# A change to a kernel

A Trainium2 kernel in raw Bass. Each change is traced through the code before it is run; then its result is given, and at the end why.

## The inputs

From the reference program:

~~~python
D_MODEL = 1024
BATCH = 1
SEQ = 256
DEPTH = 1
CHUNK = 64
D_MIX = D_MODEL
GM_GROUPS = 8
GM_GROUP_DIM = 64
GM_WIDTH = GM_GROUPS * GM_GROUP_DIM
GM_BLOCK = 128
DN_HEADS = 4
DN_HEAD_DIM = 128
DN_WIDTH = DN_HEADS * DN_HEAD_DIM
DN_CONV = 4
D_IN = 2 * GM_WIDTH + 4 * DN_WIDTH + 2 * DN_HEADS
D_FF = 2816
EPS = 1e-6
DEPTH_2 = 2
HEAD_DIM = 64
FOX_HEADS = 8
FOX_WIDTH = FOX_HEADS * HEAD_DIM
POOL_GROUPS = 4
POOL_WINDOWS = (2, 4, 8, 16)
POOL_WIDTH = D_MODEL - FOX_WIDTH
POOL_GROUP_DIM = POOL_WIDTH // POOL_GROUPS
Q_BLOCK = 128
IN_COLS = 4 * FOX_WIDTH + FOX_HEADS + POOL_WIDTH
SPLITS = (FOX_WIDTH, 2 * FOX_WIDTH, 3 * FOX_WIDTH, 4 * FOX_WIDTH, 4 * FOX_WIDTH + FOX_HEADS)
RWKV_HEADS = D_MODEL // HEAD_DIM
DECAY_LORA = 64
AAA_LORA = 64
MV_LORA = 32
GATE_LORA = 160
D_FF_2 = -(-(8 * D_MODEL) // (3 * 256)) * 256
RMS_EPS = 1e-6
GN_EPS = 64e-5
N_EVEN = (DEPTH_2 + 1) // 2
N_ODD = DEPTH_2 // 2
_drawn_inputs = setup_inputs
def setup_inputs(seed=0):
    out = dict(first_inputs(seed))
    for name, value in second_inputs(seed + 1).items():
        if name != "x":
            out[name + "_2"] = value
    return out
def setup_inputs(seed=0):
    import zlib
    import numpy as np
    out = dict(_drawn_inputs(seed))
    spreads = {}
    factors = {'gm_ln_b': 6.432,
     'hy_q_gain_2': 4.054,
     'hy_k_gain_2': 4.273,
     'rw_k_k_2': 6.054,
     'rw_ln_b_2': 6.831}
    for name, (base, spread) in spreads.items():
        noise = np.random.default_rng([zlib.crc32(name.encode()), seed]).standard_normal(out[name].shape)
        drawn = base * np.exp(spread * noise) if base else spread * noise
        out[name] = __import__('jax').numpy.asarray(drawn.astype(out[name].dtype))
    for name, factor in factors.items():
        out[name] = (out[name] * factor).astype(out[name].dtype)
    return out
~~~

## The kernel

This version passes the check below. Parts that the changes do not touch are left out, as marked.

~~~python
from contextlib import ExitStack
import numpy as np
import concourse.bass as bass
from concourse import mybir
P = 128
TOK = 256
TT = TOK // P
D = 1024
KT = D // P
FF = 2816
GROUPS = FF // 256
CHUNK_COLS = 2048
RAW = 3
SPLIT = 3
# ... lines 15 to 19 left out
AX_X = mybir.AxisListType.X
# ... lines 21 to 25 left out
def stream_plan(stages):
    names = []
    for s in stages:
        if s[0] == "ffn":
            names += ffn_chunks(s[1])
        if s[0] == "mix1":
            names += [("w_in", 0, j) for j in MIX1_ORDER] + [("w_out", 0, j) for j in range(4)]
        if s[0] == "fox":
            names += [("hy_w_in", 0, j) for j in FOX_ORDER] + [("hy_w_out", 0, j) for j in range(4)]
# ... lines 35 to 42 stand in the diff
STAGES = [("ffn", 0), ("mix1", 0), ("ffn", 1), ("rms", 0), ("fox", 0), ("ffn", 2), ("rwkv", 0), ("ffn", 3)]
def col_chunk(w, c0, n=256):
    part = w[:, c0:c0 + n]
    if part.shape[1] < 256:
        part = np.concatenate([part, np.zeros((w.shape[0], 256 - part.shape[1]), w.dtype)], 1)
    return part.reshape(KT, P, 256).transpose(1, 0, 2).reshape(P, CHUNK_COLS)
def row_chunk(w, g):
    return w[g * 256:(g + 1) * 256].reshape(2, P, D).transpose(1, 0, 2).reshape(P, CHUNK_COLS)
def lay_out_chunk(name, a):
    kind, f, j = name
    ffn = {0: ("ffn1_w_gate", "ffn1_w_up", "ffn1_w_down", 0), 1: ("ffn2_w_gate", "ffn2_w_up", "ffn2_w_down", 0),
           2: ("ffn_w_gate_2", "ffn_w_up_2", "ffn_w_down_2", 0), 3: ("ffn_w_gate_2", "ffn_w_up_2", "ffn_w_down_2", 1)}
    if kind in ("gate", "up", "down"):
# ... lines 56 to 93 left out
    cols, at = [], {}
    n = 0
    for name, m in parts.items():
        at[name] = n
# ... lines 98 to 114 left out
CONSTS, CONST_AT = shape_constants()
# ... lines 116 to 118 left out
VEC_AT = {}
# ... lines 120 to 135 left out
def build(nc, stream, consts, vectors, x_in, rows, kept_x, out):
    names = stream_plan(STAGES)
    CH = {name: c for c, name in enumerate(names)}
    NCH = len(names)
    ctx = ExitStack()
    with ctx:
# ... lines 142 to 145 left out
        raw = sb("raw", [P, RAW, CHUNK_COLS])
        whi = sb("whi", [P, SPLIT, CHUNK_COLS], F32R)
        wlo = sb("wlo", [P, SPLIT, CHUNK_COLS], F32R)
        hhi = sb("hhi", [P, KT, TOK], F32R)
        hlo = sb("hlo", [P, KT, TOK], F32R)
# ... lines 151 to 153 left out
        con = sb("con", [P, CONSTS.shape[1]])
        vec = sb("vec", [P, VEC_COLS])
        stat = sb("stat", [P, 64])
        ARENA = 23360
        arena = sb("arena", [P, ARENA])
        psum = ctx.enter_context(nc.psum_tensor("psum", [P, 8, 512], F32))
        def const(name, n=P):
            return con[:, CONST_AT[name]:CONST_AT[name] + n]
# ... lines 162 to 170 left out
        xn = area(0, TT, D)
        junk = area(2048, TT, D)
        sg = area(4096, 2, 512)
        act = area(5120, 2, 512)
        S = {}
        def s(name):
            if name not in S:
                S[name] = sem(name)
            return S[name]
        raw_loaded = [sem(f"raw_loaded{i}") for i in range(RAW)]
# ... lines 181 to 184 left out
        x_ready = S["x_ready"]
        high_made, low_made, chunk_used = S["high_made"], S["low_made"], S["chunk_used"]
# ... lines 187 to 196 left out
        def high(eng, c, i=None):
            loaded, used, slot = 16 * (c // RAW + 1), c - SPLIT + 1, c % SPLIT
# ... lines 199 to 203 left out
        for k_, st_ in enumerate(STAGES):
# ... lines 205 to 207 left out
        norm_of, last_use, n = {}, {}, 0
        for st in STAGES:
# ... lines 210 to 212 left out
        firsts = [CH.get(("gate", st[1], 0)) for st in STAGES]
        class Highs:
            def __init__(self, eng):
                self.eng, self.next = eng, 0
            def upto(self, c):
                while self.next <= min(c, NCH - 1):
                    high(self.eng, self.next)
                    self.next += 1
        def three_passes(out, w_hi, w_lo, h_hi, h_lo, weights_stand, start, stop):
            if weights_stand:
                nc.tensor.matmul(out, w_hi, h_hi, start=start, stop=False)
                nc.tensor.matmul(out, w_hi, h_lo, start=False, stop=False)
                return nc.tensor.matmul(out, w_lo, h_hi, start=False, stop=stop)
# ... lines 226 to 258 stand in the diff
            for b in range(4):
                eng.wait_ge(S["turned"], 4 * n + b + 1)
                for k in (2 * b, 2 * b + 1):
# ... lines 262 to 273 stand in the diff
                    eng.wait_ge(S["h_high"], 8 * n + 2 * b + 2)
                    ins = nc.vector.scalar_tensor_tensor(
                        out=hlo[:, k, :], in0=psum[:, b, (k % 2) * 256:(k % 2) * 256 + 256],
                        scalar=vec[:, gain + k:gain + k + 1], in1=hhi[:, k, :].bitcast(F32),
                        op0=ALU.mult, op1=ALU.subtract)
                    ins.then_inc(S["h_low"], 1)
            eng.wait_ge(S["h_low"], 8 * n + 8)
            nc.vector.tensor_copy(stat[:, 6:7], stat[:, 5:6]).then_inc(S["rms_scale"], 1)
        def norm_tensor(eng, n):
            for b in range(4):
                if n:
                    eng.wait_ge(S["h_low"], 8 * n)
                for k in (2 * b, 2 * b + 1):
                    for m in range(TT):
                        eng.wait_ge(S["rows_scaled"], 2 * n + m + 1)
                        at = (k % 2) * 256 + m * P
                        mm = nc.tensor.transpose(psum[:, b, at:at + P], xn[:, m, k * P:(k + 1) * P], const("ident"))
                mm.then_inc(S["turned"], 1)
# ... lines 292 to 304 stand in the diff
                    eng.wait_ge(act_low, GROUPS * f + more(g + 1, 2))
                    for m in range(TT):
                        for half in range(2):
                            for j in range(2):
                                t = (slice(None), b, j, slice(m * P, m * P + P))
# ... lines 310 to 322 stand in the diff
            with eng.Fori(0, (GROUPS - 3) // 2) as i:
                group(c0 + 8, 3, i=i)
                group(c0 + 11, 4, i=i)
            step("down", c0 + 32, GROUPS - 1, stop=True)
        def ffn_scalar(eng, f, highs):
            silu_done, act_high, product = s("ffn_silu_done"), s("ffn_act_high"), s("ffn_product")
            c0 = CH[("gate", f, 0)]
            def silu(c, g, i=None):
                more = lambda v, k: v if i is None else v + k * i
                eng.wait_ge(chunk_used, more(c + 1, 6))
# ... lines 333 to 371 left out
        def ffn_vector(eng, f, factor):
            silu_done, act_high, act_low = s("ffn_silu_done"), s("ffn_act_high"), s("ffn_act_low")
            product = s("ffn_product")
            c0 = CH[("gate", f, 0)]
            def group(c, g, i=None):
# ... lines 377 to 379 left out
                eng.wait_ge(chunk_used, more(c + 2, 6))
# ... lines 381 to 385 left out
                nc.vector.tensor_tensor(flat(alo), act[:, b, :], flat(ahi).bitcast(F32), ALU.subtract)\
                    .then_inc(act_low, 1)
            group(c0, 0)
            group(c0 + 2, 1)
            group(c0 + 5, 2)
# ... lines 391 to 399 stand in the diff
        LEVELS = (2, 4, 8, 16, 32)
        for n_ in ("inv_start", "inv_turned", "inv_copied", "inv_x", "inv_masked", "inv_summed", "inv_updated"):
            s(n_)
        INV = {k: S[k] for k in S if k.startswith("inv_")}
        def inverse_start(steps, LT, TTr, op):
            for g in range(2):
                steps(nc.vector.tensor_tensor(TTr[g], LT[g], four(const("level1")), ALU.mult))
                nc.vector.tensor_tensor(TTr[g], four(const("ident")), TTr[g], op).then_inc(INV["inv_start"], 1)
# ... lines 408 to 425 left out
                    mm = nc.tensor.transpose(bank4(2 * g)[:, h, :], TTr[g][:, h, :], const("ident"))
# ... lines 427 to 449 left out
        def bank2(b):
            return psum[:, b, :].rearrange("p (a n) -> p a n", a=2)
# ... lines 452 to 459 left out
        def project(eng, name, form, **kw):
            c, q = CH[name], PROJ[name]
            eng.wait_ge(low_made, c + 1)
            if q >= 2:
                eng.wait_ge(bank_read[6 + q % 2], q // 2)
            form(c % SPLIT, 6 + q % 2, **kw).then_inc(chunk_used, 1)
        def project_half(eng, name, form, half):
# ... lines 467 to 471 left out
            if half == 1:
                mm.then_inc(chunk_used, 1)
        def projected(eng, name):
            eng.wait_ge(chunk_used, CH[name] + 1)
        def read(ins, name):
            return ins.then_inc(bank_read[proj_bank(name)], 1)
        def add_out(eng, kind):
            for j in range(4):
                name = (kind, 0, j)
# ... lines 481 to 488 stand in the diff
                if j < 2:
# ... lines 490 to 496 stand in the diff
        Dm = [area(0 + 512 * g, 4, P) for g in range(2)]
        LTm = [area(1024 + 512 * g, 4, P) for g in range(2)]
        ATm = [area(2048 + 512 * g, 4, P) for g in range(2)]
# ... lines 500 to 510 left out
        ws = area(16432, 8, P)
        Om = area(16432, 2, 512)
        lnp = area(17456, 2, 512)
        gbias = area(18480, 4, P)
# ... lines 515 to 520 left out
        dnn = area(22832, P)
        alog = area(22960, 8)
# ... lines 523 to 534 left out
        mh = lambda v: v.rearrange("p (m h) -> p m h", m=2)
        KV_BANKS = (2, 3, 4, 0)
        DLOG_BANKS = (1, 5)
# ... lines 538 to 551 stand in the diff
            eng.wait_ge(s("m1_y"), 1)
            read(nc.scalar.activation(mh(ba_beta), bank2(proj_bank(("w_in", 0, 12)))[:, :, 0:4], ACT.Sigmoid),
                 ("w_in", 0, 12))
            steps(nc.scalar.activation(ba_abs, ba_y, ACT.Abs))
            eng.wait_ge(S["m1_loaded"], 96)
            nc.scalar.activation(ealog, alog[:, 0:4], ACT.Exp).then_inc(s("m1_sp"), 1)
            steps(nc.scalar.activation(ba_abs, ba_abs, ACT.Exp, scale=-1.0))
            nc.scalar.activation(ba_l, ba_abs, ACT.Ln, bias=stat[:, 62:63]).then_inc(s("m1_sp"), 1)
# ... lines 560 to 574 left out
            def root(b, count):
                eng.wait_ge(s("m1_sums"), count)
                nc.scalar.activation(rs[:, 2 * b:2 * b + 2, :], bank2(b), ACT.Sqrt, scale=float(P) if b < 2 else 1.0,
                                     bias=stat[:, 61:62] if b < 2 else stat[:, 63:64]).then_inc(s("m1_root"), 1)
# ... lines 579 to 608 left out
            nc.scalar.activation(lnr[:, 0:2], mv.rearrange("p (m k) -> p m k", m=2)[:, :, 1], ACT.Sqrt,
                                 bias=stat[:, 63:64]).then_inc(s("m1_lnroot"), 1)
            gelu(1, yraw[:, 2:4, :])
            for c in range(4):
# ... lines 613 to 616 left out
                for h in range(4):
                    nc.scalar.activation(OQ[r, h, :], psum[r, 1, h * P:(h + 1) * P], ACT.Copy,
                                         scale=ex[r, c // 2, 0, h:h + 1]).then_inc(s("m1_oq"), 1)
# ... lines 620 to 626 left out
            for m in range(2):
                eng.wait_ge(s("m1_o"), 2 * m + 2)
                nc.scalar.activation(osq[:, m, :], Om[:, m, :], ACT.Square).then_inc(s("m1_osq"), 1)
            eng.wait_ge(s("m1_osum"), 2)
            nc.scalar.activation(ort, osum, ACT.Sqrt, scale=1.0 / P, bias=stat[:, 63:64]).then_inc(s("m1_oroot"), 1)
            eng.wait_ge(s("m1_gated"), 2)
            eng.wait_ge(chunk_used, CH[("w_in", 0, 11)] + 1)
            nc.scalar.activation(hhi[:, 0:4, :], yraw, ACT.Copy).then_inc(s("m1_yhi"), 1)
            for b in range(2):
                eng.wait_ge(s("m1_oturned"), b + 1)
                nc.scalar.activation(hhi[:, 4 + 2 * b:6 + 2 * b, :], bank2(b), ACT.Copy).then_inc(s("m1_yhi"), 1)
# ... lines 638 to 643 stand in the diff
            eng.wait_ge(s("m1_loaded"), 96)
            nc.vector.tensor_tensor(mh(ba_y), bank2(proj_bank(("w_in", 0, 12)))[:, :, 4:8],
                                    alog[:, 4:8].rearrange("p (a h) -> p a h", a=1).broadcast_to((P, 2, 4)), ALU.add)\
# ... lines 647 to 708 left out
                steps(nc.vector.tensor_tensor(Dm[m], Dm[m], four(const("upto")), ALU.mult))
# ... lines 710 to 785 left out
            nc.vector.tensor_tensor(hlo[:, 0:4, :], yraw, hhi[:, 0:4, :].bitcast(F32), ALU.subtract).then_inc(s("m1_ylo"), 1)
            for b in range(2):
                eng.wait_ge(S["m1_yhi"], b + 2)
                nc.vector.tensor_tensor(hlo[:, 4 + 2 * b:6 + 2 * b, :], bank2(b), hhi[:, 4 + 2 * b:6 + 2 * b, :].bitcast(F32),
# ... lines 790 to 808 stand in the diff
            for j in (8, 9):
                project(eng, ("w_in", 0, j), columns_out)
            square_sums(0)
# ... lines 812 to 825 left out
                    mm = nc.tensor.transpose(bank4(KV_BANKS[k])[:, h, :], qkv[:, t0 + h, m * P:(m + 1) * P], const("ident"))
# ... lines 827 to 831 left out
                nc.tensor.matmul(bank4(b), const("upto"), ngB[m], start=True, stop=False)
# ... lines 833 to 900 left out
            for b in range(2):
                for k in range(2):
                    for m in range(2):
# ... lines 904 to 924 stand in the diff
                    xs = x[:, m, half * 512:half * 512 + 512]
                    nc.vector.scalar_tensor_tensor(out=xs, in0=xs, scalar=stat[:, 12 + m:13 + m],
                                                   in1=fin[:, half * 512:half * 512 + 512], op0=ALU.mult, op1=ALU.mult)\
                        .then_inc(x_ready, 1)
# ... lines 929 to 938 left out
        pw = area(14528, 4, P)
# ... lines 940 to 944 left out
        fb, f_y, f_abs, f_l, f_n = (sf[:, 16 * k:16 * k + 16] for k in range(5))
        fmax, fneg = sf[:, 80:104], sf[:, 104:128]
        fsum, frec = sf[:, 128:144], sf[:, 144:160]
        fpart = sf[:, 160:176]
        UNITS = [(0, [p, p + 2, p + 4, p + 6]) for p in range(2)] + \
                [(1, [p + 4 * k, p + 4 * k + 2]) for k in range(2) for p in range(2)]
# ... lines 951 to 960 stand in the diff
                highs.upto(CH[N(j)] + 2)
                projected(eng, N(j))
            highs.upto(CH[N(8)] + 2)
# ... lines 964 to 966 left out
            nc.scalar.activation(f_l, f_abs, ACT.Ln, bias=stat[:, 62:63]).then_inc(s("m2_l"), 1)
            for k, j in enumerate((0, 1, 2, 3)):
                ready(j)
                b = proj_bank(N(j))
                nc.scalar.activation(fqk[:, 2 * k:2 * k + 2, :], bank2(b), ACT.Copy).then_inc(s("m2_qk"), 1)
# ... lines 972 to 975 left out
            for b in range(4):
                eng.wait_ge(s("m2_sums"), b + 1)
                nc.scalar.activation(frs[:, 2 * b:2 * b + 2, :], bank2(b), ACT.Sqrt, scale=1.0 if b < 2 else 1.0 / 64,
                                     bias=stat[:, 60:61] if b < 2 else stat[:, 63:64]).then_inc(s("m2_root"), 1)
# ... lines 980 to 988 left out
            for u, (m, heads) in enumerate(UNITS):
# ... lines 990 to 993 left out
                for k, h in enumerate(heads):
                    nc.scalar.activation(FP[:, u % 2, k * keys:(k + 1) * keys], FL[:, u % 2, k * keys:(k + 1) * keys], ACT.Exp,
                                         bias=fneg[:, 4 * u + k:4 * u + k + 1], accum_out=fsum[:, 8 * m + h:8 * m + h + 1])\
# ... lines 997 to 1002 left out
            for b in range(2):
                eng.wait_ge(s("m2_pooled"), b + 1)
                for g in (2 * b, 2 * b + 1):
                    nc.scalar.activation(hhi[:, 4 + g, :], bank2(b)[:, g % 2, :], ACT.Copy,
                                         scale=vec[:, VEC_AT["pool_scale"] + g:VEC_AT["pool_scale"] + g + 1])\
# ... lines 1008 to 1013 left out
        def fox_vector(eng, st):
# ... lines 1015 to 1082 left out
            for b in range(2):
                eng.wait_ge(s("m2_yhi"), 2 * b + 2)
                for g in (2 * b, 2 * b + 1):
                    nc.vector.scalar_tensor_tensor(out=hlo[:, 4 + g, :], in0=bank2(b)[:, g % 2, :],
                                                   scalar=vec[:, VEC_AT["pool_scale"] + g:VEC_AT["pool_scale"] + g + 1],
                                                   in1=hhi[:, 4 + g, :].bitcast(F32), op0=ALU.mult, op1=ALU.subtract)\
                        .then_inc(s("m2_ylo"), 1)
            for b in range(2):
                eng.wait_ge(s("m2_yhi"), 5 + b)
                nc.vector.tensor_tensor(hlo[:, 2 * b:2 * b + 2, :], bank2(2 + b), hhi[:, 2 * b:2 * b + 2, :].bitcast(F32),
                                        ALU.subtract).then_inc(s("m2_ylo"), 1)
            add_out(eng, "hy_w_out")
# ... lines 1095 to 1103 stand in the diff
            for b in range(4):
                eng.wait_ge(bank_read[proj_bank(N(b))], PROJ[N(b)] // 2 + 1)
                nc.tensor.matmul(psum[:, b, :], const("same64"), fsq[:, 2 * b:2 * b + 2, :], start=True, stop=True)\
# ... lines 1107 to 1144 left out
                    mm = nc.tensor.transpose(bank4(2 + u % 2)[:, k, :], FP[:, u % 2, k * P:(k + 1) * P], const("ident"))
# ... lines 1146 to 1151 left out
            eng.wait_ge(s("m2_loaded"), 32)
# ... lines 1153 to 1158 left out
            for b in range(2):
                for k in range(2):
                    for m in range(2):
# ... lines 1162 to 1168 stand in the diff
        rr = ar[:, 1, :, :]
        kx = area(4096, 8, 256)
        sw = area(6144, 8, 256)
# ... lines 1172 to 1197 left out
        yt = area(0, 8, 256)
# ... lines 1199 to 1203 left out
        V_AT = lambda name, k: vec[:, VEC_AT[name] + k:VEC_AT[name] + k + 1]
# ... lines 1205 to 1211 left out
        def variant_used(eng, v):
            if v in (1, 2, 3):
                eng.wait_ge(s("rw_first"), v)
            if v > 3:
                eng.wait_ge(chunk_used, CH[RW(FIRST_OF[v - 1] + 3)] + 1)
        def counted(eng, name, k, chunk):
            if k < 4:
                eng.wait_ge(s(name), k)
            else:
# ... lines 1221 to 1233 stand in the diff
                eng.wait_ge(S["turned"], 4 * n + b + 1)
                for k in (2 * b, 2 * b + 1):
                    nc.scalar.activation(ht[:, k, 1:257], psum[:, b, (k % 2) * 256:(k % 2) * 256 + 256], ACT.Copy,
                                         scale=V_AT(NORMS[n], k)).then_inc(S["h_high"], 1)
            highs.upto(L0 + 2)
# ... lines 1239 to 1244 left out
            eng.wait_ge(chunk_used, L0)
# ... lines 1246 to 1249 left out
            nc.scalar.activation(lw[64:128, 0, :], psum[64:128, 0, 256:512], ACT.Copy).then_inc(s("rw_lw"), 1)
# ... lines 1251 to 1346 left out
            for b in range(4):
                counted(eng, "rw_out", b + 1, L2)
                for k in (2 * b, 2 * b + 1):
                    nc.scalar.activation(yt[:, k, :], bank2(b % 2)[:, k % 2, :], ACT.Identity, scale=V_AT("ln_w", k),
                                         bias=V_AT("ln_b", k)).then_inc(s("rw_yt"), 1)
# ... lines 1352 to 1354 left out
                nc.scalar.activation(hhi[:, 2 * b:2 * b + 2, :], yt[:, 2 * b:2 * b + 2, :], ACT.Copy).then_inc(s("rw_yhi"), 1)
            for j in range(4):
                highs.upto(CH[("rw_o", 0, j)] + 3)
# ... lines 1358 to 1369 stand in the diff
                eng.wait_ge(S["h_high"], 8 * n + 2 * b + 2)
                for k in (2 * b, 2 * b + 1):
                    nc.vector.tensor_tensor(shifted[:, k, :], ht[:, k, 0:256], ht[:, k, 1:257], ALU.subtract)\
# ... lines 1373 to 1379 stand in the diff
                for k in range(8):
                    mu = VEC_AT["mu"] + 8 * VARIANTS[v] + k
                    nc.vector.scalar_tensor_tensor(out=variant_x[:, k, :], in0=shifted[:, k, :], scalar=vec[:, mu:mu + 1],
                                                   in1=ht[:, k, 1:257], op0=ALU.mult, op1=ALU.add).then_inc(s("rw_mixed"), 1)
# ... lines 1384 to 1393 left out
            nc.vector.tensor_tensor(wa_lo, lw[:, 0, :], wa_hi.bitcast(F32), ALU.subtract).then_inc(s("rw_lwlo"), 1)
# ... lines 1395 to 1463 left out
                        nc.vector.tensor_tensor(LT7[g][:, k, :], bank2(b % 4)[:, :, 0:P], two("before", P), ALU.mult)
                        nc.vector.tensor_tensor(RB[w % 2][g][:, k, :], bank2(b % 4)[:, :, P:2 * P], two("upto", P), ALU.mult)\
# ... lines 1466 to 1516 left out
            next_state(3, 0)
            variance(0)
            centre(1)
# ... lines 1520 to 1535 stand in the diff
            n = norm_of[st]
            norm_tensor(eng, n)
            eng.wait_ge(low_made, L0 + 1)
            def first(v, bank, half, slot, at, width, stride):
# ... lines 1540 to 1547 left out
            first(0, 0, 0, L0 % SPLIT, 0, P, 256).then_inc(s("rw_first"), 1)
            first(1, 0, 1, L0 % SPLIT, 0, P, 256).then_inc(s("rw_first"), 1)
            first(2, 1, 0, L0 % SPLIT, P, P, 256).then_inc(chunk_used, 1)
# ... lines 1551 to 1598 left out
                        mm = nc.tensor.transpose(bank4(4 * m + b)[:, k, :], bkT[m][:, b // 2, 4 * (b % 2) + k, :], const("ident"))
# ... lines 1600 to 1689 left out
            for b in range(4):
# ... lines 1691 to 1697 left out
                for k in range(2):
                    o = bank2(4 + b % 2)[:, k, :]
                    at = (2 * b + k) * P
                    w = (slice(None), L2 % SPLIT, slice(at, at + P))
                    three_passes(o, whi[w], wlo[w], gm_hi, gm_lo, True, True, False)
# ... lines 1703 to 1717 stand in the diff
                    .then_inc(raw_loaded[r], 16)
            with sp.Fori(1, STREAM_STOPS // RAW) as i:
                for r in range(RAW):
                    load(i, r)
            for r in range(RAW):
                if r == STREAM_STOPS % RAW:
                    sp.wait_ge(s("rw_ysum"), 8)
# ... lines 1725 to 1728 left out
            for c in range(NCH // RAW * RAW, NCH):
                sp.wait_ge(low_made, c - 2)
                sp.dma_start(raw[:, c % RAW, :], stream[c]).then_inc(raw_loaded[c % RAW], 16)
            sp.wait_ge(x_ready, 4 * len(STAGES))
            sp.dma_start(out.rearrange("(m p) d -> p m d", p=P), x[:, :, :]).then_inc(S["stored"], 16)
            sp.wait_ge(S["stored"], 16)
        @block.gpsimd
        def _(pool):
            def low(c, i=None):
                slot = c % SPLIT
# ... lines 1739 to 1743 left out
                    low(r, i)
            for c in range(NCH // 3 * 3, NCH):
                low(c)
# ... lines 1747 to 1758 stand in the diff
                if st[0] == "rms":
                    rms_scalar(act_eng, k)
                if st[0] == "fox":
                    fox_scalar(act_eng, highs, st)
                if st[0] == "rwkv":
                    rwkv_scalar(act_eng, highs, st)
        @block.vector
        def _(dve):
            nc.vector.memset(stat[:, 63:64], EPS).then_inc(S["eps_ready"], 1)
            nc.vector.memset(stat[:, 62:63], 1.0).then_inc(S["eps_ready"], 1)
            nc.vector.memset(stat[:, 61:62], P * EPS).then_inc(S["eps_ready"], 1)
            nc.vector.memset(stat[:, 60:61], 64 * EPS).then_inc(S["eps_ready"], 1)
            nc.vector.memset(stat[:, 59:60], 64e-5).then_inc(S["eps_ready"], 1)
            dve.wait_ge(S["x_loaded"], 16)
            dve.wait_ge(S["const_loaded"], 32)
# ... lines 1774 to 1798 left out
def kernel(**inputs):
# ... lines 1800 to 1803 left out
    stream = np.stack([lay_out_chunk(n, a) for n in names])
    rows = {"gm_w_s": a["gm_w_s"][0], "gm_ln_g": a["gm_ln_g"][0], "gm_ln_b": a["gm_ln_b"][0],
# ... lines 1806 to 1808 left out
    rows = {k: np.ascontiguousarray(v) for k, v in rows.items()}
# ... lines 1810 to 1817 left out
~~~

## The check

Each version is built for the chip and then run in the instruction-level simulator with its race detector on. The run must end, and the outputs must be finite and agree with the reference within bounds. A version can fail by a data race, a semaphore race, a deadlock, NaN or inf, wrong values, a read of memory that it has not written, or a refusal by the build. The simulator fills memory that was never written with NaN and refuses most reads of bytes that still belong to an earlier tile.

## Change 1, to the kernel above

~~~diff
--- before.py
+++ after.py
@@ -35,8 +35,8 @@
         if s[0] == "rwkv":
             names += RWKV_ORDER
     return names
-MIX1_ORDER = [12, 6, 7, 4, 5, 8, 9, 2, 3, 0, 1, 10, 11]
-FOX_ORDER = [8, 0, 1, 2, 3, 4, 5, 9, 10, 6, 7]
+MIX1_ORDER = [6, 12, 7, 4, 5, 8, 9, 2, 3, 0, 1, 10, 11]
+FOX_ORDER = [0, 8, 1, 2, 3, 4, 5, 9, 10, 6, 7]
 RWKV_ORDER = [("lora", 0, 0), ("lora", 0, 1)] + [("rw", 0, j) for j in (4, 5, 6, 7, 0, 1, 2, 3, 8, 9, 10, 11)] + \
     [("lora", 0, 2)] + \
     [("rw_o", 0, j) for j in range(4)]
@@ -226,33 +226,69 @@
             nc.tensor.matmul(out, h_hi, w_hi, start=start, stop=False)
             nc.tensor.matmul(out, h_hi, w_lo, start=False, stop=False)
             return nc.tensor.matmul(out, h_lo, w_hi, start=False, stop=stop)
-        def columns_out(slot, bank, hi=hhi, lo=hlo, halves=(0, 1)):
+        def columns_out(slot, bank, hi=hhi, lo=hlo, halves=(0, 1), wait=None):
             for j in halves:
                 for k in range(KT):
+                    if wait and j == 0:
+                        wait(k)
                     w = (slice(None), slot, slice(k * 256 + j * P, k * 256 + j * P + P))
                     mm = three_passes(psum[:, bank, j * 256:(j + 1) * 256], whi[w], wlo[w], hi[:, k, :], lo[:, k, :],
                                       True, k == 0, k == KT - 1)
             return mm
-        def tokens_out(slot, bank, hi=hhi, lo=hlo, n=256, halves=(0, 1)):
+        def tokens_out(slot, bank, hi=hhi, lo=hlo, n=256, halves=(0, 1), order=range(KT), wait=None):
             for m in halves:
-                for k in range(KT):
+                for k in order:
+                    if wait and m == 0:
+                        wait(k)
                     w = (slice(None), slot, slice(k * 256, k * 256 + n))
                     t = (slice(None), k, slice(m * P, m * P + P))
                     mm = three_passes(psum[:, bank, m * 256:m * 256 + n], whi[w], wlo[w], hi[t], lo[t],
-                                      False, k == 0, k == KT - 1)
+                                      False, k == order[0], k == order[-1])
             return mm
         NORMS = ["ffn1_norm", "mix_norm", "ffn2_norm", "mix_norm_2a", "ffn_norm_2a", "mix_norm_2b", "ffn_norm_2b"]
-        def norm_scalar(eng, n, last_use, stage):
+        def pieces(stage):
+            if stage and STAGES[stage - 1][0] in ("mix1", "fox", "rwkv"):
+                return [[(m, slice(j * 256, j * 256 + 256)) for m in range(TT)] for j in range(4)]
+            return [[(m, slice(half * 512, half * 512 + 512))] for m in range(TT) for half in range(2)]
+        SQUARES, SUMS = {}, {}
+        for k_, st_ in enumerate(STAGES):
+            if st_[0] != "rms":
+                n_ = norm_of[st_]
+                ops = sum(len(part) for part in pieces(k_))
+                SQUARES[n_] = SQUARES.get(n_ - 1, 0) + ops
+                SUMS[n_] = ops // TT
+        def mean_squares(eng, n, stage):
+            nc.scalar.activation(stat[:, 40 + n:41 + n], stat[:, 63:64], ACT.Sqrt)
             if n == 0:
                 eng.wait_ge(S["x_loaded"], 16)
             else:
-                eng.wait_ge(x_ready, 4 * stage)
-                eng.wait_ge(S["rms_scale"], 2 * n)
+                eng.wait_ge(S["rms_scale"], 3 * n)
+            at = [16, 20]
+            for i, part in enumerate(pieces(stage)):
+                if n:
+                    eng.wait_ge(x_ready, 4 * (stage - 1) + i + 1)
+                for m, cols in part:
+                    nc.scalar.activation(junk[:, m, cols], x[:, m, cols], ACT.Square, scale=1.0 / 32,
+                                         accum_out=stat[:, at[m]:at[m] + 1]).then_inc(S["rms_squares"], 1)
+                    at[m] += 1
+            eng.wait_ge(S["rms_scale"], 3 * n + 1)
+            nc.scalar.activation(stat[:, 2:4], stat[:, 0:2], ACT.Sqrt, bias=stat[:, 63:64]).then_inc(S["rms_root"], 1)
+        def scaled_rows(eng, n):
+            eng.wait_ge(S["rms_squares"], SQUARES[n])
+            nc.vector.tensor_reduce(stat[:, 0:2], stat[:, 16:24].rearrange("p (m i) -> p m i", m=2)[:, :, 0:SUMS[n]],
+                                    AX_X, ALU.add).then_inc(S["rms_scale"], 1)
+            eng.wait_ge(S["rms_root"], n + 1)
+            nc.vector.reciprocal(stat[:, 4:6], stat[:, 2:4]).then_inc(S["rms_scale"], 1)
+            eng.wait_ge(S["rms_scale"], 3 * n + 2)
             for m in range(TT):
-                nc.scalar.activation(junk[:, m, :], x[:, m, :], ACT.Square, scale=1.0 / 32, accum_out=stat[:, m:m + 1])\
-                    .then_inc(S["rms_squares"], 1)
-            eng.wait_ge(S["rms_squares"], 2 * (n + 1))
-            nc.scalar.activation(stat[:, 2:4], stat[:, 0:2], ACT.Sqrt, bias=stat[:, 63:64]).then_inc(S["rms_root"], 1)
+                nc.vector.tensor_scalar(xn[:, m, :], x[:, m, :], stat[:, 4 + m:5 + m], None, ALU.mult)\
+                    .then_inc(S["rows_scaled"], 1)
+        def norm_scalar(eng, n, last_use, stage, highs=None, load=None):
+            mean_squares(eng, n, stage)
+            if load:
+                load()
+            if n == 0:
+                highs.upto(1)
             if last_use is not None:
                 eng.wait_ge(chunk_used, last_use + 1)
             gain = VEC_AT[NORMS[n]]
@@ -262,12 +298,7 @@
                     nc.scalar.activation(hhi[:, k, :], psum[:, b, (k % 2) * 256:(k % 2) * 256 + 256], ACT.Copy,
                                          scale=vec[:, gain + k:gain + k + 1]).then_inc(S["h_high"], 1)
         def norm_vector(eng, n):
-            eng.wait_ge(S["rms_root"], n + 1)
-            nc.vector.reciprocal(stat[:, 4:6], stat[:, 2:4]).then_inc(S["rms_scale"], 1)
-            eng.wait_ge(S["rms_scale"], 2 * n + 1)
-            for m in range(TT):
-                nc.vector.tensor_scalar(xn[:, m, :], x[:, m, :], stat[:, 4 + m:5 + m], None, ALU.mult)\
-                    .then_inc(S["rows_scaled"], 1)
+            scaled_rows(eng, n)
             gain = VEC_AT[NORMS[n]]
             for b in range(4):
                 for k in (2 * b, 2 * b + 1):
@@ -292,13 +323,13 @@
         def ffn_tensor(eng, f, n):
             product, act_low = s("ffn_product"), s("ffn_act_low")
             c0 = CH[("gate", f, 0)]
-            def step(kind, c, g, start=False, stop=False, i=None):
+            def step(kind, c, g, start=False, stop=False, i=None, wait=None):
                 b, slot, more = g % 2, c % SPLIT, lambda v, k: v if i is None else v + k * i
                 eng.wait_ge(low_made, more(c + 1, 6))
                 if kind == "gate":
                     if g >= 2:
                         eng.wait_ge(product, GROUPS * f + more(g - 1, 2))
-                    columns_out(slot, b).then_inc(chunk_used, 1)
+                    columns_out(slot, b, wait=wait).then_inc(chunk_used, 1)
                 if kind == "up":
                     columns_out(slot, 2 + b).then_inc(chunk_used, 1)
                 if kind == "down":
@@ -310,13 +341,14 @@
                                 w = (slice(None), slot, slice(j * D + half * 512, j * D + half * 512 + 512))
                                 mm = three_passes(psum[:, 4 + 2 * m + half, :], whi[w], wlo[w], ahi[t], alo[t],
                                                   False, start and j == 0, stop and j == 1)
+                            if stop and (m, half) != (1, 1):
+                                mm.then_inc(s("ffn_out"), 1)
                     mm.then_inc(chunk_used, 1)
             def group(c, g, start=False, i=None):
                 step("gate", c, g, i=i)
                 step("up", c + 1, g, i=i)
                 step("down", c + 2, g - 1, start=start, i=i)
-            eng.wait_ge(S["h_low"], 8 * n + 8)
-            step("gate", c0, 0)
+            step("gate", c0, 0, wait=lambda k: eng.wait_ge(S["h_low"], 8 * n + k + 1))
             step("up", c0 + 1, 0)
             group(c0 + 2, 1, start=True)
             group(c0 + 5, 2)
@@ -391,9 +423,12 @@
             with eng.Fori(0, (GROUPS - 3) // 2) as i:
                 group(c0 + 8, 3, i)
                 group(c0 + 11, 4, i)
-            eng.wait_ge(chunk_used, c0 + 33)
             for m in range(TT):
                 for half in range(2):
+                    if (m, half) == (1, 1):
+                        eng.wait_ge(chunk_used, c0 + 33)
+                    else:
+                        eng.wait_ge(s("ffn_out"), 3 * f + 2 * m + half + 1)
                     xs = x[:, m, half * 512:half * 512 + 512]
                     nc.vector.scalar_tensor_tensor(out=xs, in0=psum[:, 4 + 2 * m + half, :], scalar=factor, in1=xs,
                                                    op0=ALU.mult, op1=ALU.add).then_inc(x_ready, 1)
@@ -481,8 +516,7 @@
                 projected(eng, name)
                 xs = x[:, :, j * 256:(j + 1) * 256]
                 nc.vector.tensor_tensor(xs, xs, bank2(6 + j % 2), ALU.add).then_inc(x_ready, 1)
-        def out_tensor(eng, kind, ready, count):
-            eng.wait_ge(ready, count)
+        def out_tensor(eng, kind, ready, order):
             for j in range(4):
                 c = CH[(kind, 0, j)]
                 eng.wait_ge(low_made, c + 1)
@@ -490,7 +524,8 @@
                     eng.wait_ge(bank_read[6 + j], sum(1 for n_, q_ in PROJ.items() if CH[n_] < c and q_ % 2 == j))
                 else:
                     eng.wait_ge(x_ready, x_base[kind] + j - 1)
-                tokens_out(c % SPLIT, 6 + j % 2).then_inc(chunk_used, 1)
+                wait = (lambda k: eng.wait_ge(ready, order[k])) if j == 0 else None
+                tokens_out(c % SPLIT, 6 + j % 2, order=list(order), wait=wait).then_inc(chunk_used, 1)
         cin = area(0, 12, 260)
         sq = area(3120, 8, 256)
         rs = area(5168, 8, 256)
@@ -538,14 +573,14 @@
         QKV = {6: 4, 7: 6, 4: 0, 5: 2, 8: 8, 9: 10}
         def mix1_scalar(eng, highs, st):
             n, stage = norm_of[st], STAGES.index(st)
-            eng.wait_ge(x_ready, 4 * stage)
-            eng.dma_start(ws, rows["gm_w_s"].rearrange("g i j -> i g j")).then_inc(s("m1_loaded"), 16)
-            eng.dma_start(lnp[:, 0, :], rows["gm_ln_g"].partition_broadcast(P)).then_inc(s("m1_loaded"), 16)
-            eng.dma_start(lnp[:, 1, :], rows["gm_ln_b"].partition_broadcast(P)).then_inc(s("m1_loaded"), 16)
-            eng.dma_start(gbias, rows["gm_bias"]).then_inc(s("m1_loaded"), 16)
-            eng.dma_start(dnn, rows["dn_norm"].partition_broadcast(P)).then_inc(s("m1_loaded"), 16)
-            eng.dma_start(alog, rows["gates"].partition_broadcast(P)).then_inc(s("m1_loaded"), 16)
-            norm_scalar(eng, n, CH[("w_in", 0, 12)] - 1, stage)
+            def load():
+                eng.dma_start(ws, rows["gm_w_s"].rearrange("g i j -> i g j")).then_inc(s("m1_loaded"), 16)
+                eng.dma_start(lnp[:, 0, :], rows["gm_ln_g"].partition_broadcast(P)).then_inc(s("m1_loaded"), 16)
+                eng.dma_start(lnp[:, 1, :], rows["gm_ln_b"].partition_broadcast(P)).then_inc(s("m1_loaded"), 16)
+                eng.dma_start(gbias, rows["gm_bias"]).then_inc(s("m1_loaded"), 16)
+                eng.dma_start(dnn, rows["dn_norm"].partition_broadcast(P)).then_inc(s("m1_loaded"), 16)
+                eng.dma_start(alog, rows["gates"].partition_broadcast(P)).then_inc(s("m1_loaded"), 16)
+            norm_scalar(eng, n, CH[("w_in", 0, 6)] - 1, stage, load=load)
             highs.upto(CH[("w_in", 0, 12)] + 2)
             steps = Steps(eng, "act_step")
             projected(eng, ("w_in", 0, 12))
@@ -638,6 +673,7 @@
             for j in range(4):
                 highs.upto(CH[("w_out", 0, j)] + 3)
         def mix1_vector(eng, st):
+            eng.wait_ge(s("masks_loaded"), 16)
             norm_vector(eng, norm_of[st])
             steps = Steps(eng, "dve_step")
             eng.wait_ge(chunk_used, CH[("w_in", 0, 12)] + 1)
@@ -790,19 +826,20 @@
                                         ALU.subtract).then_inc(s("m1_ylo"), 1)
             add_out(eng, "w_out")
         def mix1_tensor(eng, st):
+            eng.wait_ge(s("masks_loaded"), 16)
             norm_tensor(eng, norm_of[st])
             eng.wait_ge(s("m1_loaded"), 96)
             for b in range(2):
                 for g in range(4):
                     mm = nc.tensor.transpose(bank4(4 + b)[:, g, :], ws[:, 4 * b + g, :], const("ident"))
                 mm.then_inc(s("m1_wturned"), 1)
-            eng.wait_ge(S["h_low"], 8 * norm_of[st] + 8)
+            project(eng, ("w_in", 0, 6), columns_out, wait=lambda k: eng.wait_ge(S["h_low"], 8 * norm_of[st] + k + 1))
             project(eng, ("w_in", 0, 12), tokens_out, n=8)
             def square_sums(b):
                 eng.wait_ge(s("m1_sq"), 2 if b >= 2 else 4)
                 nc.tensor.matmul(psum[:, b, :], const("ones"), sq[:, 2 * b:2 * b + 2, :], start=True, stop=True)\
                     .then_inc(s("m1_sums"), 1)
-            for j in (6, 7, 4, 5):
+            for j in (7, 4, 5):
                 project(eng, ("w_in", 0, j), columns_out)
             square_sums(2)
             square_sums(3)
@@ -904,21 +941,27 @@
                         mm = nc.tensor.transpose(psum[:, b, k * 256 + m * P:k * 256 + m * P + P],
                                                  Om[:, m, (2 * b + k) * P:(2 * b + k) * P + P], const("ident"))
                 mm.then_inc(s("m1_oturned"), 1)
-            out_tensor(eng, "w_out", s("m1_ylo"), 3)
+            out_tensor(eng, "w_out", s("m1_ylo"), {0: 1, 1: 1, 2: 1, 3: 1, 4: 2, 5: 2, 6: 3, 7: 3})
         rsq = area(2048, TT, D)
         fin = area(4096, D)
         def rms_scalar(eng, stage):
-            eng.wait_ge(x_ready, 4 * stage)
+            nc.scalar.activation(stat[:, 50:51], stat[:, 63:64], ACT.Sqrt)
+            eng.wait_ge(x_ready, 4 * (stage - 1) + 1)
             eng.dma_start(fin, rows["final_norm"].partition_broadcast(P)).then_inc(s("fin_loaded"), 16)
-            for m in range(TT):
-                nc.scalar.activation(rsq[:, m, :], x[:, m, :], ACT.Square, scale=1.0 / 32, accum_out=stat[:, 8 + m:9 + m])\
+            for i in range(4):
+                m, cols = i // 2, slice((i % 2) * 512, (i % 2) * 512 + 512)
+                eng.wait_ge(x_ready, 4 * (stage - 1) + i + 1)
+                nc.scalar.activation(rsq[:, m, cols], x[:, m, cols], ACT.Square, scale=1.0 / 32, accum_out=stat[:, 24 + i:25 + i])\
                     .then_inc(s("fin_squares"), 1)
-            eng.wait_ge(S["fin_squares"], 2)
+            eng.wait_ge(s("fin_scale"), 1)
             nc.scalar.activation(stat[:, 10:12], stat[:, 8:10], ACT.Sqrt, bias=stat[:, 63:64]).then_inc(s("fin_root"), 1)
         def rms_vector(eng):
+            eng.wait_ge(s("fin_squares"), 4)
+            nc.vector.tensor_reduce(stat[:, 8:10], stat[:, 24:28].rearrange("p (m i) -> p m i", m=2), AX_X, ALU.add)\
+                .then_inc(s("fin_scale"), 1)
             eng.wait_ge(s("fin_root"), 1)
-            nc.vector.reciprocal(stat[:, 12:14], stat[:, 10:12]).then_inc(s("fin_scale"), 1)
-            eng.wait_ge(S["fin_scale"], 1)
+            nc.vector.reciprocal(stat[:, 12:14], stat[:, 10:12]).then_inc(S["fin_scale"], 1)
+            eng.wait_ge(S["fin_scale"], 2)
             eng.wait_ge(s("fin_loaded"), 16)
             for m in range(TT):
                 for half in range(2):
@@ -951,10 +994,10 @@
         mh8 = lambda v: v.rearrange("p (m h) -> p m h", m=2)
         def fox_scalar(eng, highs, st):
             n, stage = norm_of[st], STAGES.index(st)
-            eng.wait_ge(x_ready, 4 * stage)
-            eng.dma_start(pw, rows["pool_w"].rearrange("g c d -> c g d")).then_inc(s("m2_loaded"), 16)
-            eng.dma_start(fb[:, 0:8], rows["f_bias"].partition_broadcast(P)).then_inc(s("m2_loaded"), 16)
-            norm_scalar(eng, n, CH[("hy_w_in", 0, 8)] - 1, stage)
+            def load():
+                eng.dma_start(pw, rows["pool_w"].rearrange("g c d -> c g d")).then_inc(s("m2_loaded"), 16)
+                eng.dma_start(fb[:, 0:8], rows["f_bias"].partition_broadcast(P)).then_inc(s("m2_loaded"), 16)
+            norm_scalar(eng, n, CH[("hy_w_in", 0, 0)] - 1, stage, load=load)
             steps = Steps(eng, "act_step")
             N = lambda j: ("hy_w_in", 0, j)
             def ready(j):
@@ -1095,9 +1138,9 @@
         def fox_tensor(eng, st):
             N = lambda j: ("hy_w_in", 0, j)
             norm_tensor(eng, norm_of[st])
-            eng.wait_ge(S["h_low"], 8 * norm_of[st] + 8)
+            project(eng, N(0), columns_out, wait=lambda k: eng.wait_ge(S["h_low"], 8 * norm_of[st] + k + 1))
             project(eng, N(8), tokens_out, n=8)
-            for j in (0, 1, 2, 3):
+            for j in (1, 2, 3):
                 project(eng, N(j), columns_out)
             for j in (4, 5):
                 project(eng, N(j), tokens_out)
@@ -1162,7 +1205,7 @@
                         mm = nc.tensor.transpose(psum[:, 2 + b, k * 256 + m * P:k * 256 + m * P + P],
                                                  yo[:, m, (2 * b + k) * P:(2 * b + k) * P + P], const("ident"))
                 mm.then_inc(s("m2_oturned"), 1)
-            out_tensor(eng, "hy_w_out", s("m2_ylo"), 6)
+            out_tensor(eng, "hy_w_out", s("m2_ylo"), {4: 1, 5: 2, 6: 3, 7: 4, 0: 5, 1: 5, 2: 6, 3: 6})
         DECAY = float(np.exp(-0.5))
         ar = area(0, 2, 8 * 256).rearrange("p s (k t) -> p s k t", k=8)
         kk = ar[:, 0, :, :]
@@ -1221,13 +1264,7 @@
                 eng.wait_ge(chunk_used, chunk + 1)
         def rwkv_scalar(eng, highs, st):
             n, stage = norm_of[st], STAGES.index(st)
-            eng.wait_ge(x_ready, 4 * stage)
-            eng.wait_ge(S["rms_scale"], 2 * n)
-            for m in range(TT):
-                nc.scalar.activation(junk[:, m, :], x[:, m, :], ACT.Square, scale=1.0 / 32, accum_out=stat[:, m:m + 1])\
-                    .then_inc(S["rms_squares"], 1)
-            eng.wait_ge(S["rms_squares"], 2 * (n + 1))
-            nc.scalar.activation(stat[:, 2:4], stat[:, 0:2], ACT.Sqrt, bias=stat[:, 63:64]).then_inc(S["rms_root"], 1)
+            mean_squares(eng, n, stage)
             eng.wait_ge(S["rows_scaled"], 2 * n + 2)
             eng.dma_start(kept_x, x[:, :, :].rearrange("p m d -> p (m d)")).then_inc(s("x_kept"), 16)
             for b in range(4):
@@ -1358,12 +1395,7 @@
         def rwkv_vector(eng, st):
             n = norm_of[st]
             steps = Steps(eng, "dve_step")
-            eng.wait_ge(S["rms_root"], n + 1)
-            nc.vector.reciprocal(stat[:, 4:6], stat[:, 2:4]).then_inc(S["rms_scale"], 1)
-            eng.wait_ge(S["rms_scale"], 2 * n + 1)
-            for m in range(TT):
-                nc.vector.tensor_scalar(xn[:, m, :], x[:, m, :], stat[:, 4 + m:5 + m], None, ALU.mult)\
-                    .then_inc(S["rows_scaled"], 1)
+            scaled_rows(eng, n)
             steps(nc.vector.memset(ht[:, :, 0:1], 0.0))
             steps(nc.vector.memset(Z, 0.0))
             for b in range(4):
@@ -1373,7 +1405,7 @@
                         .then_inc(S["h_low"], 1)
             eng.wait_ge(S["h_low"], 8 * n + 8)
             nc.vector.tensor_copy(stat[:, 6:7], stat[:, 5:6]).then_inc(S["rms_scale"], 1)
-            eng.wait_ge(S["rms_scale"], 2 * n + 2)
+            eng.wait_ge(S["rms_scale"], 3 * n + 3)
             def mix_variant(v):
                 if v:
                     eng.wait_ge(s("rw_xlo"), 4 * v)
@@ -1520,16 +1552,19 @@
             normed(0)
             variance(1)
             normed(1)
+            def y_low(b):
+                k = slice(2 * b, 2 * b + 2)
+                eng.wait_ge(s("rw_yhi"), b + 1)
+                nc.vector.tensor_tensor(hlo[:, k, :], yt[:, k, :], hhi[:, k, :].bitcast(F32), ALU.subtract)\
+                    .then_inc(s("rw_ylo"), 1)
             for b in range(4):
                 k = slice(2 * b, 2 * b + 2)
                 eng.wait_ge(s("rw_yt"), 2 * b + 2)
                 steps(nc.vector.tensor_tensor(yt[:, k, :], yt[:, k, :], bank2(2 + b % 2), ALU.add))
                 nc.vector.tensor_tensor(yt[:, k, :], yt[:, k, :], bank2(4 + b % 2), ALU.mult).then_inc(s("rw_gated"), 1)
-            for b in range(4):
-                k = slice(2 * b, 2 * b + 2)
-                eng.wait_ge(s("rw_yhi"), b + 1)
-                nc.vector.tensor_tensor(hlo[:, k, :], yt[:, k, :], hhi[:, k, :].bitcast(F32), ALU.subtract)\
-                    .then_inc(s("rw_ylo"), 1)
+                if b:
+                    y_low(b - 1)
+            y_low(3)
             eng.wait_ge(s("x_back"), 16)
             add_out(eng, "rw_o")
         def rwkv_tensor(eng, st):
@@ -1703,15 +1738,17 @@
                     w = (slice(0, 32), L2 % SPLIT, slice(D + at, D + at + P))
                     mm = three_passes(o, whi[w], wlo[w], gt_hi[0:32], gt_lo[0:32], True, False, True)
                 mm.then_inc(chunk_used if b == 3 else s("rw_out"), 1)
-            out_tensor(eng, "rw_o", s("rw_ylo"), 4)
+            out_tensor(eng, "rw_o", s("rw_ylo"), {k: k // 2 + 1 for k in range(KT)})
         block = ctx.enter_context(nc.Block())
         @block.sync
         def _(sp):
             sp.dma_start(x[:, :, :], x_in.rearrange("(m p) d -> p m d", p=P)).then_inc(S["x_loaded"], 16)
-            sp.dma_start(con[:, :], consts).then_inc(S["const_loaded"], 16)
+            sp.dma_start(con[:, 0:P], consts[:, 0:P]).then_inc(S["const_loaded"], 16)
+            sp.dma_start(raw[:, 0, :], stream[0]).then_inc(raw_loaded[0], 16)
             sp.dma_start(vec[:, :], vectors).then_inc(S["const_loaded"], 16)
-            for c in range(RAW):
+            for c in range(1, RAW):
                 sp.dma_start(raw[:, c, :], stream[c]).then_inc(raw_loaded[c], 16)
+            sp.dma_start(con[:, P:], consts[:, P:]).then_inc(s("masks_loaded"), 16)
             def load(i, r):
                 sp.wait_ge(low_made, 3 * i + (r - 2))
                 sp.dma_start(raw[:, r, :], stream[bass.ds(3 * i + r, 1), :, :].rearrange("a p n -> p (a n)"))\
@@ -1747,12 +1784,11 @@
         @block.scalar
         def _(act_eng):
             highs = Highs(act_eng)
-            highs.upto(2)
             act_eng.wait_ge(S["const_loaded"], 32)
             act_eng.wait_ge(S["eps_ready"], 5)
             for k, st in enumerate(STAGES):
                 if st[0] == "ffn":
-                    norm_scalar(act_eng, norm_of[st], firsts[k] - 1 if k else None, k)
+                    norm_scalar(act_eng, norm_of[st], firsts[k] - 1 if k else None, k, highs)
                     ffn_scalar(act_eng, st[1], highs)
                 if st[0] == "mix1":
                     mix1_scalar(act_eng, highs, st)
~~~

### Trace

1. The hunks, in order.
 - `MIX1_ORDER` and `FOX_ORDER`: 6 before 12, and 0 before 8. Bank parity 6/7 changes.
 - `columns_out`/`tokens_out`: per-k `wait`, and `order`.
 - `pieces`, `SQUARES`, `SUMS`, `mean_squares`, `scaled_rows`: stat columns 16:24 and 40+n, `rms_squares`, three `rms_scale` per norm; `highs.upto(1)` inside norm 0.
 - `ffn_tensor`: `wait` per k on the first gate (bank 0), and new `ffn_out`. `ffn_vector`: waits on `ffn_out`.
 - `out_tensor`: per-k waits. mix1 and fox: later loads, order of first projections, `masks_loaded`.
 - `rms_scalar`/`rms_vector`: partial sums in stat 24:28, `fin_scale` to 2.
 - rwkv: shared norm helpers, interleaved `y_low`.
 - sync: `con` split into two DMAs; chunk 0 loaded earlier. Scalar block: `highs.upto(2)` removed.

2. Orders. If `PROJ` follows the order list, chunk 6 has q=0 (bank 6) and 12 has q=1 (bank 7). Chunk 7 has q=2 and waits `bank_read[6]` for 1, the read of chunk 6. With L = CH of chunk 6, `highs.upto(CH[12]+2)` reaches L+3, whose use bound is L+1, met when project 6 finishes. Of the weight chunks, that project needs only the low part of L. No cycle appears. The `PROJ` definition is left out.

3. Square counts. Norms 0 to 6 stand at stages 0, 1, 2, 4, 5, 6, 7. `pieces` gives 4, 4, 8, 4, 8, 4, 8 operations, so `SQUARES` is 4, 8, 16, 20, 28, 32, 40 and `SUMS` is 2, 2, 4, 2, 4, 2, 4. At stage 2, m=0 fills 16..19 and m=1 fills 20..23, and the view of `stat[:, 16:24]` has i=4. At stage 1 it takes 0:2, columns 16, 17, 20, 21, all freshly written. Counts agree.

4. `rms_scale`. Per norm: reduce, reciprocal, final copy, so 3. The scalar waits 3n before overwriting accumulators, 3n+1 before the root; the vector waits 3n+2 before `tensor_scalar`, and rwkv waits 3n+3 at the end. Does the vector read its own x unordered? Its `rms_root` wait follows the scalar's last x wait, 4*(stage-1)+4, so x is complete. Closed.

5. Could the earlier `junk` writes (2048..4095) hit live data? After mix1, fox or rwkv, `x_ready` 4*(stage-1)+1 follows the vector's first `add_out`, hence `chunk_used` of the first output chunk, hence every low part. After an ffn, sg is at 4096 and act at 5120. The `fin` load into 4096..5119 overlaps sg, but the first x write waits on `ffn_out`, behind `act_low`, which follows the last product. Closed as far as printed; the homes of `ahi` and `alo` are left out.

6. `ffn_out`. The last down step increments after (0,0), (0,1), (1,0): 3 per f. The vector waits 3f+1, 3f+2, 3f+3, then `chunk_used` c0+33. Banks 4, 5, 6, 7 are separate, so reading 4 while 5 is written touches different banks. Closed.

7. `out_tensor`. For mix1, `m1_ylo` 1 gives k 0..3, 2 gives 4, 5 and 3 gives 6, 7. For fox, `m2_ylo` 1..4 gives k 4..7, 5 gives 0, 1 and 6 gives 2, 3. `start` is at order[0], `stop` at order[-1]. Outputs go to banks 6 and 7; for `m1_ylo` and `m2_ylo` the vector reads banks 0 to 3. Closed.

8. The first gate of an ffn: `step("gate", c0, 0, wait=lambda k: eng.wait_ge(S["h_low"], 8 * n + k + 1))`. With g=0, b = 0, so `columns_out(slot, 0)` writes `psum[:, 0, 0:256]` for j=0. Who else holds bank 0? `norm_tensor` put transposes there: k=0 in columns 0:256, k=1 in 256:512. The vector computes `hlo[:, k, :]` from `psum[:, b, (k % 2) * 256:...]`, one `h_low` per k.
 - The vector waits `h_high` 8n+2, so both scalar reads of bank 0 are over.
 - It runs k=0 (bank 0, columns 0:256), and `h_low` becomes 8n+1.
 - It goes on at once to k=1, reading bank 0, columns 256:512.
 - The tensor engine's wait(0) needs only 8n+1. Its next instructions are the three passes for k=0 into bank 0, columns 0:256.
 - wait(1), for 8n+2, comes only after those three matmuls.

9. Does anything else order that pair? `low_made` c0+1 concerns weights and can be met long before. `product` is waited on only for g >= 2. The removed `eng.wait_ge(S["h_low"], 8 * n + 8)` was what held the gate back until all vector reads of banks 0 to 3 ended. The bytes are disjoint, but the Trainium skill's PSUM page says two engines must not access one bank in the same partitions at once, even at disjoint columns, and that the hardware raises a collision instead of stalling. Both accesses cover all 128 partitions. The existing vector wait, `8 * n + 2 * b + 2`, takes both scalar reads of a bank together, which fits a rule kept per bank.

10. Do the sister places suffer? In mix1 and fox the early projection goes to bank 6 or 7 while the vector reads 0 to 3, so they are clean. Later matmuls of the ffn gate, k >= 1, touch bank 0 after `h_low` 8n+2 and do not meet the vector's reads of banks 1 to 3.

11. Remaining places. `y_low(0)` runs after the second `rw_gated`, so it does not hold back the first two gatings; the tensor waits there are left out. `fin_scale`: reduce 1, reciprocal 2, waits match. `const_loaded` is still 32 from two DMAs; masks have their own wait in mix1, and norm 0 needs only ident, whose offset 0 is in left-out lines. `highs.upto(1)` leaves chunk 2 to `ffn_scalar`, whose calls are left out; its weight is wanted only at the group-1 gate.

12. Forecast: waits and counts hold up where printed, and the new fault is the k=0 gate matmul writing PSUM bank 0 beside the vector's k=1 read of bank 0. It arises in the very first ffn, and nothing separates the two. A hidden missing high part for chunk 2 would be a hang, but that is only possible. The expected first failure is the bank conflict, reported as a data race.

Verdict before the run: it fails with a data race (chance of passing: 14 in 100).

### Result

The version failed with a data race.

~~~text
PsumBankConflict: PSUM bank conflict (core 0): PE WRITE(psum) and the earlier DVE READ(psum) both use PSUM bank 0, partitions 0-31, and nothing orders them: the earlier instruction is DVE instruction #11 and engine PE is only synchronized with DVE instructions through #10.
Prior Instruction I-1564 : DVE TensorScalarPtr wait:S[h_high]>=2 out=[dt.float32r@hlo_set+256:[[2048, 128], [1, 256]]] in=[dt.float32@psum_set+256:[[4096, 128], [1, 256]], dt.float32@vec_set+1:[[214, 128], [1, 1]], dt.float32@hhi_set+256:[[2048, 128], [1, 256]]] op0=AluOpType.mult reverse0=False op1=AluOpType.subtract reverse1=False apply_transpose=False is_tensor_scalar_addr=False is_scalar_tensor_tensor=True is_tensor_tensor_scan=False negate_second_output=False  update:S[h_low]++1
Current Instruction I-3082 :  PE Matmult wait:S[h_low]>=1 out=[dt.float32@psum_set:[[4096, 128], [1, 256]]] in=[dt.float32r@hhi_set:[[2048, 128], [1, 256]], dt.float32r@whi_set:[[6144, 128], [1, 128]]] start_tensor_calc=True stop_tensor_calc=False tile_size=(128, 128) tile_position=(0, 0) 
~~~

## Trying a fix

Steps 8 and 9 found this fault. PE Matmult I-3082 waits only for `h_low` 1 and writes bank 0, while DVE I-1564, the k=1 subtraction, may still read columns 256 to 511. A repair can hold the k=0 passes until both reads of bank 0 end.

~~~diff
--- before.py
+++ after.py
@@ -349,5 +349,5 @@
                 step("up", c + 1, g, i=i)
                 step("down", c + 2, g - 1, start=start, i=i)
-            step("gate", c0, 0, wait=lambda k: eng.wait_ge(S["h_low"], 8 * n + k + 1))
+            step("gate", c0, 0, wait=lambda k: eng.wait_ge(S["h_low"], 8 * n + max(k + 1, 2)))
             step("up", c0 + 1, 0)
             group(c0 + 2, 1, start=True)
~~~

The k=0 matmul now waits for `h_low` 8n+2, so both vector reads of bank 0 precede it, and through `h_high` both scalar reads too. Later k still wait singly, beside reads of banks 1 to 3 only. The vector reaches that count without the gate, so no cycle arises. What remains is a fault that the early stop hid, in left-out `PROJ`, the `ffn_scalar` calls after `highs.upto(1)`, or arena overlaps. Chance of passing: 86 in 100.

The patched version passed the check.

The run confirms that holding the k=0 passes until `h_low` 8n+2 removes the conflict, and that no hidden fault followed in the check; the patched version was not run on a chip. The patch cures the fault. It gives up one overlap, the k=0 gate passes beside the vector's k=1 subtraction; later k keep their single waits. The early projections of mix1 and fox use banks 6 and 7, so they need no such wait.

## Why change 1 failed

The deciding rule is kept per bank and quadrant, not per byte: the Trainium skill's PSUM page says a TensorE write and a VectorE read there at once raise `PSUM_COLLISION`, even at disjoint columns, and that reads can return wrong data. Before the change, `eng.wait_ge(S["h_low"], 8 * n + 8)` put every such read first. On a chip the kernel would be exposed to that error and to wrong values in the read whenever the two overlap in time (not run).

The trace in hindsight. Step 8 decided it, finding the k=0 write behind 8n+1 against the k=1 read of columns 256:512, and step 9 looked for any other order; both hold. Steps 2, 5 and 11 lean on left-out lines: the definition of `PROJ`, the homes of `ahi` and `alo`, and the calls in `ffn_scalar`. The patched version keeps the new projection orders and `highs.upto(1)` and passes, so for the check the possible hang named in step 12 is absent there.

To carry over. When one wait for a whole phase is split into waits per tile, check by PSUM bank and quadrant, not by byte, that the consumer accesses no bank and quadrant that another engine may still be reading or writing.
